# Two-layer conditioned transformer trunk with gated FFNs and an attention mixer

A Trainium2 kernel in Tile, and a series of changes to it. Each change is traced through the code, then its result is given.

The kernel runs six sublayers from `SUBS`: per layer an FFN, an attention mixer and a second FFN, each ending in `boundary`, which adds the gated residual and prepares the next norm. All weights and modulation matrices form one `stream`; `load_next` brings units into four `raw` buffers by DMA, and `pump` takes them in order, half a unit at a time. A weight half becomes a high and a low tile in the 23-slot `w4` tag, budgeted by `live`, and each product with it is three matmuls into PSUM. A `col` unit is reduced on VectorE into shift and scale, while a `gate` unit is accumulated into the single-buffered `gacc`, which `gate_bcast` sums over partitions with a matmul against `ones` and stores as `g` for `residual`. Tile dependencies order readers and writers, and a new tile of a tag waits until an earlier tile's last access has released a slot.

## The inputs

The reference program's inputs, by name, type and shape:

~~~text
x: float32 [1, 256, 1024]
c: float32 [1, 1024]
ada_w: float32 [2, 1024, 9216]
ada_b: float32 [2, 9216]
norm_g: float32 [2, 3, 1024]
ffn_wg: float32 [2, 2, 1024, 2816]
ffn_wu: float32 [2, 2, 1024, 2816]
ffn_wd: float32 [2, 2, 2816, 1024]
w_in: float32 [2, 1024, 2304]
qk_g: float32 [2, 2, 64]
lam_p: float32 [2, 4, 64]
subln_g: float32 [2, 128]
w_ba: float32 [2, 512, 1024]
w_bb: float32 [2, 512, 1024]
w_gate: float32 [2, 1024, 2048]
b_gate: float32 [2, 2048]
w_o: float32 [2, 1024, 1024]
final_g: float32 [1024]
~~~

## The kernel

This version passes the check below. Parts that the changes do not touch are left out, as marked.

~~~python
import math
import numpy as np
import concourse.bass as bass
from concourse import mybir
from concourse.masks import make_identity
F32 = mybir.dt.float32
F32R = mybir.dt.float32r
AF = mybir.ActivationFunctionType
ALU = mybir.AluOpType
AX = mybir.AxisListType
P = 128
D = 1024
S = 256
L = 2
F = 2816
NS = F // 256
NK = D // P
EPS = 1e-6
RAW_BUFS = 4
NSLOT = 23
RAW_BUFS = 4
NB2 = 12
TAIL = 3
def trunk(tc, a):
    nc = tc.nc
    with (
        tc.tile_pool(name="wp", bufs=1) as wp,
        tc.tile_pool(name="sb", bufs=1) as sb,
        tc.tile_pool(name="ps", bufs=1, space=bass.MemoryType.PSUM) as ps,
        tc.manual_schedule(),
    ):
        uid = [0]
        live = {"w": 0, "a": 0}
        cap_w = [NSLOT]
        def nm(s):
            uid[0] += 1
            return f"{s}_{uid[0]}"
        def gen(name="gen"):
            return ps.tile([P, 512], F32, tag="gen", bufs=4, name=nm(name))
        def accb(name="acc"):
            return ps.tile([P, 512], F32, tag="acc", bufs=4, name=nm(name))
        def b2(name, shape=(P, 512), dt=F32):
            return sb.tile(list(shape), dt, tag="b2", bufs=NB2, name=nm(name))
        def slot(name, shape, dt=F32, kind="a"):
            live[kind] += 1
            assert live["w"] + live["a"] <= NSLOT, (name, live)
            return wp.tile(list(shape), dt, tag="w4", bufs=NSLOT, name=nm(name))
        def free(n=1, kind="a"):
            live[kind] -= n
        def small(name, shape, bufs=6):
            return sb.tile(list(shape), F32, tag=f"sm{int(np.prod(shape[1:]))}", bufs=bufs, name=nm(name))
        def const(name, shape, dt=F32):
            return sb.tile(list(shape), dt, tag=name, bufs=1, name=name)
        def mm3(out, Lh, Ll, Rh, Rl, start, stop):
            nc.tensor.matmul(out, Lh, Rh, start=start, stop=False, skip_group_check=True)
            nc.tensor.matmul(out, Ll, Rh, start=False, stop=False, skip_group_check=True)
            nc.tensor.matmul(out, Lh, Rl, start=False, stop=stop, skip_group_check=True)
        cb = const("cb", [P, D])
        nc.sync.dma_start(cb, a["c"].broadcast_to([P, D]))
        h = [const(f"h{t}", [P, D]) for t in range(2)]
        for t in range(2):
            nc.sync.dma_start(h[t], a["x"][t * P:(t + 1) * P, :])
        ccol = const("ccol", [P, NK])
        abc = const("abc", [P, L, 3, 2, NK])
        ngc = const("ngc", [P, L, 3, NK])
        ident = const("ident", [P, P])
        make_identity(nc, ident)
        ones = const("ones", [P, P])
        nc.gpsimd.memset(ones, 1.0)
        mhalf = const("mhalf", [P, 8])
        nc.gpsimd.memset(mhalf, -0.5)
        def pow_half(out, in_):
            nc.gpsimd.tensor_tensor(out, in_, mhalf[:, 0:in_.shape[1]], op=ALU.pow)
        SUBS = [(l, s) for l in range(L) for s in range(3)]
        def cols(l, s):
            return [("col", l, s, w, u) for u in range(4) for w in (1, 0)]
        def gates(l, s):
            return [("gate", l, s, u) for u in range(4)]
        def weights(l, s):
            if s == 1:
                q = [("in", l, 0, 0), ("in", l, 0, 1), ("kv", l)]
                q += [("in", l, i, k) for i in (1, 2, 3) for k in range(2)]
                q += [("gt", l, j) for j in range(8)]
                q += [("wb", l, 0), ("wb", l, 1), ("wo", l, 0), ("wb", l, 2), ("wb", l, 3)]
                q += [("wo", l, j) for j in (1, 2, 3)]
                return q
            w = s // 2
            q = []
            for i in range(NS):
                q += [("gu", l, w, i, 0), ("gu", l, w, i, 1)]
                if i > 0:
                    q.append(("dn", l, w, i - 1))
            return q + [("dn", l, w, NS - 1)]
        ada_in = {
            (0, 0): gates(0, 0) + cols(0, 1) + gates(0, 1) + cols(0, 2)[:4],
            (0, 1): cols(0, 2)[4:],
            (0, 2): gates(0, 2) + cols(1, 0) + gates(1, 0),
            (1, 0): cols(1, 1) + gates(1, 1) + cols(1, 2),
            (1, 1): [],
            (1, 2): gates(1, 2),
        }
        stream = []
        for l, s in SUBS:
            w = weights(l, s)
            ad = list(ada_in[(l, s)])
            if (l, s) == (0, 0):
                c = cols(0, 0)
                g = [("gu", 0, 0, i, k) for k in range(2) for i in range(3)]
                stream += c[0:2] + g[0:2] + c[2:4] + g[2:3] + c[4:6] + g[3:5] + c[6:8] + g[5:6]
                w = [u for u in w if u not in g]
                lo, hi = 2, len(w) - 8
            elif s == 1:
                lo, hi = len(w) - 9, len(w) - 3
            else:
                lo, hi = 3, len(w) - 8
            n = len(ad)
            put = 0
            for i, u in enumerate(w):
                stream.append(u)
                want = n if i >= hi else (0 if i < lo else (i - lo + 1) * n // (hi - lo))
                while put < want:
                    stream.append(ad[put])
                    put += 1
        SRC = {
            "in": lambda u: a["w_in5"][u[1], u[2], u[3]],
            "kv": lambda u: a["w_kv"][u[1]],
            "gt": lambda u: a["w_gate"][u[1], u[2]],
            "wb": lambda u: a["w_b"][u[1], u[2]],
            "wo": lambda u: a["w_o"][u[1], u[2]],
            "gu": lambda u: a["w_gu"][u[1], u[2], u[3], u[4]],
            "dn": lambda u: a["w_d"][u[1], u[2], u[3]],
            "col": lambda u: a["ada_t"][u[1], u[2], u[3], u[4]],
            "gate": lambda u: a["ada_g"][u[1], u[2], u[3]],
        }
        raws = {}
        nload = [0]
        def load_next():
            if nload[0] < len(stream):
                u = stream[nload[0]]
                nload[0] += 1
                raw = wp.tile([P, 2048], F32, tag="raw", bufs=RAW_BUFS, name=nm("raw"))
                nc.sync.dma_start(raw, SRC[u[0]](u))
                raws[u] = raw
        mods = {}
        def mod_of(l, s):
            if (l, s) not in mods:
                mods[(l, s)] = {
                    "raw": [sb.tile([P, NK], F32, tag=f"mraw{w}", bufs=3, name=nm("mraw")) for w in range(2)],
                    "a": sb.tile([P, NK], F32, tag="ma", bufs=3, name=nm("ma")),
                    "sh": sb.tile([P, NK], F32, tag="msh", bufs=3, name=nm("msh")),
                }
            return mods[(l, s)]
        def ada_col(u, r, i):
            _, l, s, which, uu = u
            m = mod_of(l, s)
            col = m["raw"][which]
            k = 2 * uu + i
            nc.vector.tensor_tensor_reduce(r, r, cb, 1.0, 0.0, op0=ALU.mult, op1=ALU.add, accum_out=col[:, k:k + 1])
            if i == 1:
                k = slice(2 * uu, 2 * uu + 2)
                if which == 0:
                    nc.vector.tensor_tensor(m["sh"][:, k], col[:, k], abc[:, l, s, 0, k], op=ALU.add)
                else:
                    tmp = small("sc1", (P, 2))
                    nc.vector.tensor_tensor(tmp, col[:, k], abc[:, l, s, 1, k], op=ALU.add)
                    nc.vector.scalar_tensor_tensor(m["a"][:, k], tmp, 1.0, ngc[:, l, s, k], op0=ALU.add, op1=ALU.mult)
        def ada_gate(u, r, i):
            _, l, s, uu = u
            m = mod_of(l, s)
            if uu == 0 and i == 0:
                if owed:
                    gate_bcast(*owed[0])
                owed.append((l, s))
                m["gacc"] = sb.tile([P, D], F32, tag="gacc", bufs=1, name=nm("gacc"))
                nc.gpsimd.memset(m["gacc"], 0.0)
                nc.sync.dma_start(m["gacc"][0:1, :], a["ada_b_row"][l, s:s + 1, :])
            acc = m["gacc"]
            k = 2 * uu + i
            nc.vector.scalar_tensor_tensor(acc, r, ccol[:, k:k + 1], acc, op0=ALU.mult, op1=ALU.add)
        owed = []
        def gate_bcast(l, s):
            m = mods[(l, s)]
            if (l, s) not in owed:
                return
            owed.remove((l, s))
            m["g"] = sb.tile([P, D], F32, tag="gbc", bufs=1, name=nm("gbc"))
            for hf in range(2):
                bank = gen("gb")
                nc.tensor.matmul(bank, ones, m["gacc"][:, hf * 512:(hf + 1) * 512], start=True, stop=True)
                nc.scalar.mul(m["g"][:, hf * 512:(hf + 1) * 512], bank, 0.5)
        halves = {}
        pos = [0, 0]
        def pump(n=1):
            while n > 0 and pos[0] < len(stream):
                u = stream[pos[0]]
                isw = u[0] not in ("col", "gate")
                if isw and live["w"] + 2 > min(cap_w[0], NSLOT - live["a"]):
                    return False
                i = pos[1]
                r = raws[u][:, i * 1024:(i + 1) * 1024]
                if isw:
                    hi = slot("whi", (P, 1024), F32R, "w")
                    lo = slot("wlo", (P, 1024), F32R, "w")
                    nc.scalar.copy(hi, r)
                    nc.vector.tensor_tensor(lo, r, hi.bitcast(F32), op=ALU.subtract)
                    halves[u + (i,)] = (hi, lo)
                elif u[0] == "col":
                    ada_col(u, r, i)
                else:
                    ada_gate(u, r, i)
                n -= 1
                if i == 1:
                    pos[0] += 1
                    pos[1] = 0
                    del raws[u]
                    load_next()
                else:
                    pos[1] = 1
            return True
        def half(u, i):
            while u + (i,) not in halves:
                assert pump(1), (u, live)
            return halves[u + (i,)]
        def done(u, i, n=2):
            del halves[u + (i,)]
            free(2, "w")
            pump(n)
        class Norm:
            def __init__(self, t):
                self.t = t
                self.ssq = small("ssq", (P, 2))
            def square(self, hf):
                junk = b2("sq")
                nc.scalar.activation(junk, h[self.t][:, hf * 512:(hf + 1) * 512], AF.Square, scale=1.0 / 32.0,
                                     accum_out=self.ssq[:, hf:hf + 1])
            def stats(self):
                ms = small("ms", (P, 1))
                nc.vector.tensor_scalar(ms, self.ssq[:, 0:1], self.ssq[:, 1:2], EPS, op0=ALU.add, op1=ALU.add)
                self.rstd = small("rstd", (P, 1))
                pow_half(self.rstd, ms)
            def scale(self):
                self.xs = []
                for hf in range(2):
                    xs = b2("xs")
                    nc.vector.tensor_scalar(xs, h[self.t][:, hf * 512:(hf + 1) * 512], self.rstd[:, 0:1], None, op0=ALU.mult)
                    self.xs.append(xs)
            def transposes(self):
                self.banks = []
                for hf in range(2):
                    bank = gen("nt")
                    for i in range(4):
                        nc.tensor.transpose(bank[:, i * P:(i + 1) * P], self.xs[hf][:, i * P:(i + 1) * P], ident)
                    self.banks.append(bank)
            def modulate(self, l, s, nT):
                m = mods[(l, s)]
                nh, nl = nT
                tok = slice(self.t * P, (self.t + 1) * P)
                for hf in range(2):
                    bank = self.banks[hf]
                    for i in range(4):
                        k = hf * 4 + i
                        nc.scalar.activation(nh[:, k, tok], bank[:, i * P:(i + 1) * P], AF.Identity,
                                             bias=m["sh"][:, k:k + 1], scale=m["a"][:, k:k + 1])
                for hf in range(2):
                    bank = self.banks[hf]
                    nf = b2("nf")
                    for i in range(4):
                        k = hf * 4 + i
                        nc.vector.tensor_scalar(nf[:, i * P:(i + 1) * P], bank[:, i * P:(i + 1) * P],
                                                m["a"][:, k:k + 1], m["sh"][:, k:k + 1], op0=ALU.mult, op1=ALU.add)
                    kk = slice(hf * 4, hf * 4 + 4)
                    nc.vector.tensor_tensor(nl[:, kk, tok], nf.rearrange("p (k x) -> p k x", k=4),
                                            nh[:, kk, tok].bitcast(F32), op=ALU.subtract)
        def new_nT():
            return (sb.tile([P, NK, S], F32R, tag="nh", bufs=1, name=nm("nh")),
                    sb.tile([P, NK, S], F32R, tag="nl", bufs=1, name=nm("nl")))
        def residual(l, s, t, hf, acc):
            g = mods[(l, s)]["g"]
            x = slice(hf * 512, (hf + 1) * 512)
            tmp = b2("res")
            nc.vector.tensor_tensor(tmp, acc, g[:, x], op=ALU.mult)
            nc.vector.tensor_tensor(h[t][:, x], h[t][:, x], tmp, op=ALU.add)
        def boundary(i, acc, order0, order1, nT_next):
            l, s = SUBS[i]
            n = [Norm(0), Norm(1)]
            def run(t, order):
                for emit, hf in order:
                    emit()
                    if hf is not None:
                        residual(l, s, t, hf, acc[t][hf])
                        n[t].square(hf)
            run(0, order0)
            n[0].stats()
            n[0].scale()
            pump(1)
            cut = next(j for j, o in enumerate(order1) if o[1] is not None) + 1
            run(1, order1[:cut])
            if nT_next is not None:
                n[0].transposes()
                n[0].modulate(*SUBS[i + 1], nT_next)
            else:
                finish(n[0])
            run(1, order1[cut:])
            n[1].stats()
            n[1].scale()
            pump(2)
            if nT_next is None:
                finish(n[1])
            return n[1]
        def new_hT():
            return (sb.tile([P, 2, S], F32R, tag="hh", bufs=3, name=nm("hh")),
                    sb.tile([P, 2, S], F32R, tag="hl", bufs=3, name=nm("hl")))
        def tok_mm(bank, ncol, unit_of, nT, t, last):
            nh, nl = nT
            tok = slice(t * P, (t + 1) * P)
            for k in range(NK):
                u, i, c = unit_of(k)
                wh, wl = half(u, i)
                mm3(bank, nh[:, k, tok], nl[:, k, tok], wh[:, c:c + ncol], wl[:, c:c + ncol], k == 0, k == NK - 1)
                if last and (k == NK - 1 or unit_of(k + 1)[0:2] != (u, i)):
                    done(u, i, 0)
                if ncol * (k + 1) % 2048 == 0:
                    pump(1)
        def gate_up_mm(g, u, unit, nT, ks, drop=True):
            nh, nl = nT
            for k in ks:
                un, i = unit(k)
                wh, wl = half(un, i)
                for c in range(2):
                    for j, bank in ((0, g), (1, u)):
                        w = slice((k % 2) * 512 + j * 256 + c * P, (k % 2) * 512 + j * 256 + (c + 1) * P)
                        mm3(bank[:, c * 256:(c + 1) * 256], wh[:, w], wl[:, w], nh[:, k, :], nl[:, k, :],
                            k == 0 and c == 0, k == NK - 1)
                if k % 2 == 1:
                    done(un, i)
        def gate_up_act(g, u):
            hh, hl = new_hT()
            sg = b2("sg")
            nc.scalar.activation(sg, g, AF.Silu)
            nc.vector.tensor_tensor(sg, u, sg, op=ALU.mult)
            sv = sg.rearrange("p (c x) -> p c x", c=2)
            nc.scalar.copy(hh, sv)
            nc.vector.tensor_tensor(hl, sv, hh.bitcast(F32), op=ALU.subtract)
            return hh, hl
        def ffn(i, nT, norm1, first, nT_next):
            l, s = SUBS[i]
            w = s // 2
            acc = []
            hT = {}
            consts = None
            def down_mm(idx, t, hf, last):
                u = ("dn", l, w, idx)
                wh, wl = half(u, hf)
                hh, hl = hT[idx]
                tok = slice(t * P, (t + 1) * P)
                for c in range(2):
                    x = slice(c * 512, (c + 1) * 512)
                    mm3(acc[t][hf], hh[:, c, tok], hl[:, c, tok], wh[:, x], wl[:, x],
                        idx == 0 and c == 0, idx == NS - 1 and c == 1)
                if last is not None:
                    done(u, hf, last)
            def down(idx):
                if not acc:
                    acc.extend([[accb("dn") for _ in range(2)] for _ in range(2)])
                for hf in range(2):
                    down_mm(idx, 0, hf, None)
                    down_mm(idx, 1, hf, 2)
            if first is not None:
                for idx, x in enumerate(first()):
                    hT[idx] = x
                start = 3
                down(0)
                down(1)
            else:
                start = 1
                hts = []
                for t in range(2):
                    bank = accb("gu")
                    tok_mm(bank, 512, lambda k: (("gu", l, w, 0, k // 4), (k // 2) % 2, (k % 2) * 512), nT, t, t == 1)
                    if t == 0:
                        norm1.transposes()
                        norm1.modulate(l, s, nT)
                    sg = b2("sg", (P, 256))
                    nc.scalar.activation(sg, bank[:, 0:256], AF.Silu)
                    ht = b2("ht", (P, 256))
                    nc.vector.tensor_tensor(ht, bank[:, 256:512], sg, op=ALU.mult)
                    hts.append(ht)
            def unit(idx):
                return lambda k: (("gu", l, w, idx, k // 4), (k // 2) % 2)
            for idx in range(start, NS):
                g, u = gen("g"), gen("u")
                gate_up_mm(g, u, unit(idx), nT, range(4))
                if idx == 1:
                    tb = gen("tb")
                    for t in range(2):
                        for c in range(2):
                            nc.tensor.transpose(tb[:, c * 256 + t * P:c * 256 + (t + 1) * P], hts[t][:, c * P:(c + 1) * P], ident)
                    tv = tb.rearrange("p (c x) -> p c x", c=2)
                    hh, hl = new_hT()
                    nc.scalar.copy(hh, tv)
                    nc.vector.tensor_tensor(hl, tv, hh.bitcast(F32), op=ALU.subtract)
                    hT[0] = (hh, hl)
                gate_up_mm(g, u, unit(idx), nT, range(4, NK))
                hT[idx] = gate_up_act(g, u)
                if idx - 1 < NS - TAIL:
                    down(idx - 1)
                if idx == 6:
                    gate_bcast(l, s)
                    if s == 0:
                        consts = mixer_consts(l)
            T = list(range(NS - TAIL, NS))
            o0 = [(lambda hf=hf: down_mm(T[0], 0, hf, None), None) for hf in range(2)]
            for hf in range(2):
                for j in T[1:]:
                    o0.append((lambda j=j, hf=hf: down_mm(j, 0, hf, None), hf if j == T[-1] else None))
            o1 = []
            for hf in range(2):
                for j in T:
                    o1.append((lambda j=j, hf=hf: down_mm(j, 1, hf, 0), hf if j == T[-1] else None))
            return boundary(i, acc, o0, o1, nT_next), consts
        mc = {}
        def mixer_consts(l):
            if not mc:
                for name in ("cos", "sin"):
                    mc[name] = const(name, [P, 2, 64])
                    nc.sync.dma_start(mc[name], a[name])
                mc["dist"] = const("dist", [P, 2, S])
                nc.sync.dma_start(mc["dist"], a["dist"])
            cos, sin = mc["cos"], mc["sin"]
            g = sb.tile([P, 2, 64], F32, tag="qkg", bufs=1, name=nm("qkg"))
            nc.sync.dma_start(g.rearrange("p a b -> p (a b)"), a["qk_g"][l:l + 1, :].broadcast_to([P, P]))
            lp = sb.tile([P, 256], F32, tag="lp", bufs=1, name=nm("lp"))
            nc.sync.dma_start(lp, a["lam_p"][l:l + 1, :].broadcast_to([P, 256]))
            bg = sb.tile([P, 16], F32, tag="bg", bufs=1, name=nm("bg"))
            nc.sync.dma_start(bg, a["b_gate_col"][l])
            sg = sb.tile([P, 1], F32, tag="subg", bufs=1, name=nm("subg"))
            nc.sync.dma_start(sg, a["subln_col"][l])
            lam_init = 0.8 - 0.6 * float(np.exp(-0.3 * l))
            C, Sn = [], []
            for w in range(2):
                ct = sb.tile([P, 2, 64], F32, tag=f"ropec{w}", bufs=1, name=nm("ropec"))
                st = sb.tile([P, 2, 64], F32, tag=f"ropes{w}", bufs=1, name=nm("ropes"))
                for t in range(2):
                    nc.vector.tensor_tensor(ct[:, t, :], cos[:, t, :], g[:, w, :], op=ALU.mult)
                    gv = g[:, w, :].rearrange("p (s f i) -> p s f i", s=2, f=2)
                    sv = sin[:, t, :].rearrange("p (s f i) -> p s f i", s=2, f=2)
                    ov = st[:, t, :].rearrange("p (s f i) -> p s f i", s=2, f=2)
                    for f in range(2):
                        nc.vector.tensor_tensor(ov[:, :, f, :], sv[:, :, f, :], gv[:, :, 1 - f, :], op=ALU.mult)
                C.append(ct)
                Sn.append(st)
            lv = lp.rearrange("p (a b d) -> p a b d", a=2, b=2)
            pr = b2("lpr", (P, 2, 64))
            nc.vector.tensor_tensor(pr, lv[:, :, 0, :], lv[:, :, 1, :], op=ALU.mult)
            ls = small("ls", (P, 2))
            nc.vector.tensor_reduce(ls, pr, axis=AX.X, op=ALU.add)
            nc.vector.tensor_scalar(bg, bg, 0.5, None, op0=ALU.mult)
            nc.vector.tensor_scalar(sg, sg, 1.0 - lam_init, None, op0=ALU.mult)
            def lam():
                le = small("le", (P, 2))
                nc.scalar.activation(le, ls, AF.Exp)
                nlam = sb.tile([P, 1], F32, tag="nlam", bufs=1, name=nm("nlam"))
                lt = small("lt", (P, 1))
                nc.vector.tensor_tensor(lt, le[:, 0:1], le[:, 1:2], op=ALU.subtract)
                nc.vector.tensor_scalar(nlam, lt, lam_init, -1.0, op0=ALU.add, op1=ALU.mult)
                return nlam
            return C, Sn, bg, sg, lam
        def mixer(i, nT, norm1, consts, nT_next):
            l = SUBS[i][0]
            nh, nl = nT
            dist = mc["dist"]
            C, Sn, bg, subg, lam = consts
            cap_w[0] = 12
            def proj(name, t):
                idx = {"qa": 0, "qd": 1, "kd": 2, "vd": 3}[name]
                bank = accb("pj")
                tok_mm(bank, 512, lambda k: (("in", l, idx, k // 4), (k // 2) % 2, (k % 2) * 512), nT, t, t == 1)
                return bank
            def proj_kv(t):
                bank = gen("kv")
                tok_mm(bank[:, 0:256], 256, lambda k: (("kv", l), k // 4, (k % 4) * 256), nT, t, t == 1)
                return bank
            def head_rstd(src, nheads):
                n = nheads * 64
                sq = b2("hsq", (P, n))
                nc.scalar.activation(sq, src, AF.Square, scale=0.125)
                ms = small("hms", (P, nheads))
                nc.vector.tensor_reduce(ms, sq.rearrange("p (h d) -> p h d", d=64), axis=AX.X, op=ALU.add)
                nc.vector.tensor_scalar(ms, ms, EPS, None, op0=ALU.add)
                r = small("hr", (P, nheads))
                pow_half(r, ms)
                return r
            def rope(src, nheads, w, t):
                n = nheads * 64
                sv = src.rearrange("p (h s f i) -> p h s f i", s=2, f=2, i=16)
                ct = C[w][:, t, :].rearrange("p (h d) -> p h d", h=1).broadcast_to([P, nheads, 64])
                st = Sn[w][:, t, :].rearrange("p (h s f i) -> p h s f i", h=1, s=2, f=2)
                q1 = b2("q1", (P, n))
# ... lines 499 to 502 left out
                for f in range(2):
                    nc.vector.tensor_tensor(q2v[:, :, :, f, :], sv[:, :, :, 1 - f, :],
                                            st[:, :, :, f, :].broadcast_to([P, nheads, 2, 16]), op=ALU.mult)
                return q1, q2
            def to_T(src, dst, t, n):
                bank = gen("tt")
                for i in range(n):
                    nc.tensor.transpose(bank[:, i * P:(i + 1) * P], src[:, i * P:(i + 1) * P], ident)
                nc.scalar.copy(dst[:, 0:n, t * P:(t + 1) * P], bank[:, 0:n * P].rearrange("p (k x) -> p k x", k=n))
            st = {"qsc": {}, "qr": {}, "kr": {}}
            kaT = sb.tile([P, 1, S], F32, tag="kaT", bufs=1, name=nm("kaT"))
            va = sb.tile([P, 2, P], F32, tag="va", bufs=1, name=nm("va"))
            def post_q(t, bank):
                r = head_rstd(bank, 8)
                q1, q2 = rope(bank, 8, 0, t)
                qr = b2("qr")
                nc.vector.tensor_tensor(qr.rearrange("p (j v d) -> p v j d", v=2, d=64),
                                        q1.rearrange("p (v j d) -> p v j d", v=2, d=64),
                                        q2.rearrange("p (v j d) -> p v j d", v=2, d=64), op=ALU.add)
                sc = sb.tile([P, 2, 4], F32, tag="qsc", bufs=2, name=nm("qsc"))
                nc.vector.tensor_scalar(sc, r.rearrange("p (v j) -> p v j", v=2), 0.125, None, op0=ALU.mult)
                st["qsc"][t], st["qr"][t] = sc, qr
            def post_kv(t, bank):
                r = head_rstd(bank[:, 0:P], 2)
                q1, q2 = rope(bank[:, 0:P], 2, 1, t)
                nc.vector.tensor_tensor(q1, q1, q2, op=ALU.add)
                nc.scalar.copy(va[:, t, :], bank[:, P:256])
                kr = b2("kr", (P, P))
                for v in range(2):
                    nc.vector.tensor_scalar(kr[:, v * 64:(v + 1) * 64], q1[:, v * 64:(v + 1) * 64], r[:, v:v + 1], None, op0=ALU.mult)
                st["kr"][t] = kr
# ... lines 534 to 556 left out
            def a_norm(jj, t):
                for v in range(2):
                    p = probs[jj, v, t]
                    rs = small("rs", (P, 2))
                    nc.vector.reciprocal(rs, sums[jj, v, t])
                    for i in range(2):
                        x = slice(i * 256, (i + 1) * 256)
                        nc.vector.tensor_scalar(p[:, x], p[:, x], rs[:, i:i + 1], None, op0=ALU.mult)
            pTs = {}
            def a_T(jj, i):
                for v in range(2):
                    bank = gen("pt")
                    for t in range(2):
                        for c in range(2):
                            nc.tensor.transpose(bank[:, c * 256 + t * P:c * 256 + (t + 1) * P],
                                                probs[jj, v, t][:, i * 256 + c * P:i * 256 + (c + 1) * P], ident)
                    pT = b2("pT")
                    nc.scalar.copy(pT, bank)
                    pTs[i, v] = pT
# ... lines 576 to 590 left out
            def qk_copy(bank):
                src = b2("qk")
                nc.scalar.copy(src, bank)
                return src
# ... lines 595 to 619 left out
            def b_norm(hd):
                for t in range(2):
                    x, sm = xs[hd, t]
                    rs = small("rs", (P, 2))
                    nc.vector.reciprocal(rs, sm)
                    c1 = small("c1", (P, 1))
                    nc.vector.tensor_tensor(c1, rs[:, 1:2], st["nlam"], op=ALU.mult)
                    nc.vector.tensor_scalar(x[:, 256:512], x[:, 256:512], c1[:, 0:1], None, op0=ALU.mult)
                    nc.vector.scalar_tensor_tensor(x[:, 0:256], x[:, 0:256], rs[:, 0:1], x[:, 256:512], op0=ALU.mult, op1=ALU.add)
            def b_T(hd):
                bank = gen("wt")
                for t in range(2):
                    for c in range(2):
                        nc.tensor.transpose(bank[:, c * 256 + t * P:c * 256 + (t + 1) * P], xs[hd, t][0][:, c * P:(c + 1) * P], ident)
                if hd % 2 == 0:
                    wTs["pair"] = slot("wT", (P, 2, 2, S))
                wTs[hd] = wTs["pair"][:, hd % 2]
                nc.scalar.copy(wTs[hd], bank.rearrange("p (c x) -> p c x", c=2))
# ... lines 638 to 653 left out
            def b_outT(t):
# ... lines 655 to 665 left out
                nf = b2("onf")
                nc.vector.tensor_scalar(nf, bank, subg[:, 0:1], None, op0=ALU.mult)
                nv = nf.rearrange("p (h x) -> p h x", h=4)
                oH, oL = st["od"]
# ... lines 670 to 673 left out
            def gate_mm(j, hf):
                if hf == 0:
                    gbank[j] = accb("gt")
                bank = gbank[j]
                for k in range(hf * 4, hf * 4 + 4):
                    wh, wl = half(("gt", l, j), hf)
                    for b in range(2):
                        w = slice((k % 4) * 256 + b * P, (k % 4) * 256 + (b + 1) * P)
                        mm3(bank[:, b * 256:(b + 1) * 256], wh[:, w], wl[:, w], nh[:, k, :], nl[:, k, :],
                            k == 0 and b == 0, k == NK - 1)
                done(("gt", l, j), hf, 1)
                if hf == 1:
                    if j % 2 == 0:
                        gts["pair"] = slot("gt", (P, 2, 2, S))
                    gt = gts["pair"][:, j % 2]
                    for b in range(2):
                        nc.scalar.activation(gt[:, b, :], bank[:, b * 256:(b + 1) * 256], AF.Tanh,
                                             bias=bg[:, b * 8 + j:b * 8 + j + 1], scale=0.5)
                    gts[j] = gt
            qa = [proj("qa", 0), None]
            norm1.transposes()
            norm1.modulate(l, 1, nT)
            kv = [proj_kv(0), None]
            st["nlam"] = lam()
# ... lines 698 to 777 left out
            def merge(jj):
# ... lines 779 to 789 left out
                for j2 in range(2):
# ... lines 791 to 795 left out
                    nc.vector.tensor_tensor(m[:, j2, 1, :], mv[:, 0, :], m[:, j2, 0, :].bitcast(F32), op=ALU.subtract)
                    ms_.append(m[:, j2])
                free(1)
            acc = []
            def wo(u, t, hf, last):
                if not acc:
                    acc.extend([[accb("wo") for _ in range(2)] for _ in range(2)])
                un = ("wo", l, u)
                tok = slice(t * P, (t + 1) * P)
                wh, wl = half(un, hf)
                for i in range(2):
                    k = u * 2 + i
                    x = slice(i * 512, (i + 1) * 512)
                    mm3(acc[t][hf], ms_[k][:, 0, tok], ms_[k][:, 1, tok], wh[:, x], wl[:, x], k == 0, k == 7)
                if last is not None:
                    done(un, hf, last)
            merge(0)
            merge(1)
            cap_w[0] = NSLOT
            for hf in range(2):
                wo(0, 0, hf, None)
# ... lines 817 to 819 left out
            free(4)
            o0 = [(lambda hf=hf: wo(1, 0, hf, None), None) for hf in range(2)]
            for hf in range(2):
                for u in (2, 3):
                    o0.append((lambda u=u, hf=hf: wo(u, 0, hf, None), hf if u == 3 else None))
            o1 = []
            for hf in range(2):
                for u in (1, 2, 3):
                    o1.append((lambda u=u, hf=hf: wo(u, 1, hf, 0), hf if u == 3 else None))
            n1 = boundary(i, acc, o0, o1, nT_next)
            free(4)
            return n1
        fin = {}
        def finish(n):
            if "g" not in fin:
                fin["g"] = sb.tile([P, D], F32, tag="gacc", bufs=1, name=nm("fgb"))
                nc.sync.dma_start(fin["g"], a["final_g"].broadcast_to([P, D]))
            for hf in range(2):
                x = slice(hf * 512, (hf + 1) * 512)
                y = b2("y")
                nc.vector.tensor_tensor(y, n.xs[hf], fin["g"][:, x], op=ALU.mult)
                nc.sync.dma_start(a["out"][n.t * P:(n.t + 1) * P, x], y)
        def first(nT):
            nh, nl = nT
            banks = [[accb("g0"), accb("u0")] for _ in range(2)] + [[gen("g0"), gen("u0")]]
            def mod_k(u):
                pump(4)
                m = mods[(0, 0)]
                nf = b2("nf", (P, 2, S))
                for i in range(2):
                    k = 2 * u + i
                    src = xsT[k // 4][:, k % 4, :]
                    nc.scalar.activation(nh[:, k, :], src, AF.Identity, bias=m["sh"][:, k:k + 1], scale=m["a"][:, k:k + 1])
                    nc.vector.tensor_scalar(nf[:, i, :], src, m["a"][:, k:k + 1], m["sh"][:, k:k + 1], op0=ALU.mult, op1=ALU.add)
                kk = slice(2 * u, 2 * u + 2)
                nc.vector.tensor_tensor(nl[:, kk, :], nf, nh[:, kk, :].bitcast(F32), op=ALU.subtract)
            def go(sl, u):
                g, ub = banks[sl]
                for k in (2 * u, 2 * u + 1):
                    un, i = ("gu", 0, 0, sl, k // 4), (k // 2) % 2
                    wh, wl = half(un, i)
                    for c in range(2):
                        for j, bank in ((0, g), (1, ub)):
                            w = slice((k % 2) * 512 + j * 256 + c * P, (k % 2) * 512 + j * 256 + (c + 1) * P)
                            mm3(bank[:, c * 256:(c + 1) * 256], wh[:, w], wl[:, w], nh[:, k, :], nl[:, k, :],
                                k == 0 and c == 0, k == NK - 1)
                done(un, i, 0)
            mod_k(0)
            pump(4)
            go(0, 0)
            go(1, 0)
            mod_k(1)
            go(0, 1)
            go(1, 1)
            pump(2)
            go(2, 0)
            go(2, 1)
            mod_k(2)
            free(1)
            pump(4)
            go(0, 2)
            go(1, 2)
            mod_k(3)
            free(1)
            go(0, 3)
            hTs = [gate_up_act(*banks[0])]
            go(1, 3)
            hTs.append(gate_up_act(*banks[1]))
            pump(2)
            go(2, 2)
            go(2, 3)
            hTs.append(gate_up_act(*banks[2]))
            pump(4)
            return hTs
        for _ in range(RAW_BUFS):
            load_next()
        nc.sync.dma_start(ccol, a["c_col"])
        nc.sync.dma_start(abc, a["ada_b_col"])
        nc.sync.dma_start(ngc, a["norm_g_col"])
        nc.scalar.activation(cb, cb, AF.Silu)
        nT = new_nT()
        xsT = [slot("xsT", (P, 4, S)) for _ in range(2)]
        for t in range(2):
            n = Norm(t)
            n.square(0)
            n.square(1)
            n.stats()
            n.scale()
            n.transposes()
            for hf in range(2):
                nc.scalar.copy(xsT[hf][:, :, t * P:(t + 1) * P], n.banks[hf].rearrange("p (k x) -> p k x", k=4))
        nc.scalar.activation(ccol, ccol, AF.Silu)
        norm1 = None
        consts = None
        for i, (l, s) in enumerate(SUBS):
            nxt = new_nT() if i + 1 < len(SUBS) else None
            if s == 1:
                norm1 = mixer(i, nT, norm1, consts, nxt)
            else:
                norm1, consts = ffn(i, nT, norm1, (lambda nT=nT: first(nT)) if i == 0 else None, nxt)
            nT = nxt
def _tables():
    pos = np.arange(S)
    row = (pos // 64 - (S // 64) // 2).astype(np.float32)
    col = (pos % 64 - 32).astype(np.float32)
    e = np.arange(0, 32, 2, dtype=np.float32) / np.float32(32)
    inv = (np.float32(1.0) / np.power(np.float32(10000.0), e, dtype=np.float32)).astype(np.float32)
    ar = (row[:, None] * inv).astype(np.float32).astype(np.float64)
    ac = (col[:, None] * inv).astype(np.float32).astype(np.float64)
    cos = np.concatenate([np.cos(ar), np.cos(ar), np.cos(ac), np.cos(ac)], 1).astype(np.float32)
    sin = np.concatenate([-np.sin(ar), np.sin(ar), -np.sin(ac), np.sin(ac)], 1).astype(np.float32)
    dist = np.abs(pos[:, None] - pos[None, :]).astype(np.float32)
    def tiles(v):
        return np.ascontiguousarray(v.reshape(2, P, -1).transpose(1, 0, 2))
    return {"cos": tiles(cos), "sin": tiles(sin), "dist": tiles(dist)}
def _layout(x, c, ada_w, ada_b, norm_g, ffn_wg, ffn_wu, ffn_wd, w_in, qk_g, lam_p, subln_g, w_ba, w_bb, w_gate, b_gate,
            w_o, final_g):
    o = {}
    def put(name, v):
        o[name] = np.ascontiguousarray(v)
    put("x", x[0])
    put("c", c)
    put("c_col", c.reshape(NK, P).T)
    ab = ada_b.reshape(L, 3, 3, D)
    put("ada_b_col", ab[:, :, 0:2].reshape(L, 3, 2, NK, P).transpose(4, 0, 1, 2, 3))
    put("ada_b_row", ab[:, :, 2])
    put("norm_g_col", norm_g.reshape(L, 3, NK, P).transpose(3, 0, 1, 2))
    aw = ada_w.reshape(L, D, 3, 3, D)
    put("ada_t", aw[:, :, :, 0:2].reshape(L, D, 3, 2, 4, 2, P).transpose(0, 2, 3, 4, 6, 5, 1).reshape(L, 3, 2, 4, P, 2048))
# ... lines 949 to 959 left out
    put("w_o", w_o.reshape(L, 4, 2, P, 2, 512).transpose(0, 1, 3, 4, 2, 5).reshape(L, 4, P, 2048))
    put("qk_g", qk_g.reshape(L, P))
    put("lam_p", lam_p.reshape(L, 256))
    put("subln_col", subln_g.reshape(L, P, 1))
# ... lines 964 to 967 left out
def kernel(**inputs):
# ... lines 969 to 974 left out
    for name, v in data.items():
        arrays[f"in_{name}_dram"] = v
        aps[name] = nc.dram_tensor(f"in_{name}_dram", v.shape, mybir.dt.from_np(v.dtype), kind="ExternalInput").ap()
    aps["out"] = nc.dram_tensor("out_0_dram", (S, D), F32, kind="ExternalOutput").ap()
# ... lines 979 to 983 left out
~~~

## The check

Each version is built for the chip and then run in the instruction-level simulator with its race detector on. The run must end, and the outputs must be finite and agree with the reference within bounds. A version can fail by a data race (a PSUM bank conflict among them), a semaphore race, a deadlock, NaN or inf, wrong values, a read of memory that it has not written, or a refusal by the build. The simulator fills memory that was never written with NaN and refuses most reads of bytes that still belong to an earlier tile. Tile gives a tile its slot at its first write; tiles of one tag take their slots in the order in which the code first writes them, while other ready work may be reordered; a deadlock over slots is found when the kernel is built.

## Change 1, to the kernel above

~~~diff
--- before.py
+++ after.py
@@ -92,11 +92,11 @@
                     q.append(("dn", l, w, i - 1))
             return q + [("dn", l, w, NS - 1)]
         ada_in = {
-            (0, 0): gates(0, 0) + cols(0, 1) + gates(0, 1) + cols(0, 2)[:4],
-            (0, 1): cols(0, 2)[4:],
+            (0, 0): gates(0, 0) + cols(0, 1) + gates(0, 1),
+            (0, 1): cols(0, 2),
             (0, 2): gates(0, 2) + cols(1, 0) + gates(1, 0),
-            (1, 0): cols(1, 1) + gates(1, 1) + cols(1, 2),
-            (1, 1): [],
+            (1, 0): cols(1, 1) + gates(1, 1) + cols(1, 2)[:4],
+            (1, 1): cols(1, 2)[4:],
             (1, 2): gates(1, 2),
         }
         stream = []
@@ -110,7 +110,7 @@
                 w = [u for u in w if u not in g]
                 lo, hi = 2, len(w) - 8
             elif s == 1:
-                lo, hi = len(w) - 9, len(w) - 3
+                lo, hi = 6, len(w) - 8
             else:
                 lo, hi = 3, len(w) - 8
             n = len(ad)
@@ -300,6 +300,7 @@
                 n[0].modulate(*SUBS[i + 1], nT_next)
             else:
                 finish(n[0])
+            pump(1)
             run(1, order1[cut:])
             n[1].stats()
             n[1].scale()
@@ -318,9 +319,7 @@
                 wh, wl = half(u, i)
                 mm3(bank, nh[:, k, tok], nl[:, k, tok], wh[:, c:c + ncol], wl[:, c:c + ncol], k == 0, k == NK - 1)
                 if last and (k == NK - 1 or unit_of(k + 1)[0:2] != (u, i)):
-                    done(u, i, 0)
-                if ncol * (k + 1) % 2048 == 0:
-                    pump(1)
+                    done(u, i)
         def gate_up_mm(g, u, unit, nT, ks, drop=True):
             nh, nl = nT
             for k in ks:
@@ -347,7 +346,6 @@
             w = s // 2
             acc = []
             hT = {}
-            consts = None
             def down_mm(idx, t, hf, last):
                 u = ("dn", l, w, idx)
                 wh, wl = half(u, hf)
@@ -404,10 +402,8 @@
                 hT[idx] = gate_up_act(g, u)
                 if idx - 1 < NS - TAIL:
                     down(idx - 1)
-                if idx == 6:
+                if idx == (6 if l == 0 else 4):
                     gate_bcast(l, s)
-                    if s == 0:
-                        consts = mixer_consts(l)
             T = list(range(NS - TAIL, NS))
             o0 = [(lambda hf=hf: down_mm(T[0], 0, hf, None), None) for hf in range(2)]
             for hf in range(2):
@@ -417,7 +413,7 @@
             for hf in range(2):
                 for j in T:
                     o1.append((lambda j=j, hf=hf: down_mm(j, 1, hf, 0), hf if j == T[-1] else None))
-            return boundary(i, acc, o0, o1, nT_next), consts
+            return boundary(i, acc, o0, o1, nT_next)
         mc = {}
         def mixer_consts(l):
             if not mc:
@@ -681,7 +677,7 @@
                         w = slice((k % 4) * 256 + b * P, (k % 4) * 256 + (b + 1) * P)
                         mm3(bank[:, b * 256:(b + 1) * 256], wh[:, w], wl[:, w], nh[:, k, :], nl[:, k, :],
                             k == 0 and b == 0, k == NK - 1)
-                done(("gt", l, j), hf, 1)
+                done(("gt", l, j), hf)
                 if hf == 1:
                     if j % 2 == 0:
                         gts["pair"] = slot("gt", (P, 2, 2, S))
@@ -916,7 +912,11 @@
             if s == 1:
                 norm1 = mixer(i, nT, norm1, consts, nxt)
             else:
-                norm1, consts = ffn(i, nT, norm1, (lambda nT=nT: first(nT)) if i == 0 else None, nxt)
+                norm1 = ffn(i, nT, norm1, (lambda nT=nT: first(nT)) if i == 0 else None, nxt)
+                if s == 0:
+                    pass
+            if i + 1 < len(SUBS) and SUBS[i + 1][1] == 1:
+                consts = mixer_consts(SUBS[i + 1][0])
             nT = nxt
 def _tables():
     pos = np.arange(S)
~~~

The change redistributes the `ada_in` units, alters where and how often `pump` runs, calls `gate_bcast` at `idx` 4 in the second layer, and moves `mixer_consts` out of `ffn` into the main loop. Two things are to be checked: whether all four gate units of a sublayer are accumulated in `gacc` before its `gate_bcast`, and whether `mixer_consts` writes its single-buffered tiles before `mixer` reads them.

For sublayer (1, 2) `ada_in` is `gates(1, 2)`, spread with `lo, hi = 3, len(w) - 8`, that is 3 and 25. `want` is `(i - 2) * 4 // 22`, which first reaches 1, 2, 3 and 4 at i = 8, 13, 19 and 24, so the four gate units follow weight units 8, 13, 19 and 24. At `idx` 4 the broadcast stands after `down(3)`, whose weight is unit 13. `pump` keeps stream order and refuses a weight half when `live["w"] + 2` exceeds 23, so at most eleven halves lie ahead: units 14 to 18 and the first half of 19.

The third gate unit is behind the refused half. `gate_bcast(1, 2)` therefore reads a `gacc` holding at most k = 0 to 3 of eight `ccol` blocks. The later blocks are added to a tile already read, and `residual` uses the partial `g` on the final output.

`mixer_consts` is issued at the end of iterations 0 and 3, and `mixer` runs in the iteration after each. That place holds, but the output is wrong.

Verdict: it gives wrong values.

Result: the version gave wrong values.

~~~text
output 0 (1, 256, 1024): relative error 3.403e-01 (under 2e-2 is asked for); farthest at (0, 48, 339): -19.387697219848633 for 8.037201881408691
~~~

## Change 2, to the kernel above

~~~diff
--- before.py
+++ after.py
@@ -92,11 +92,11 @@
                     q.append(("dn", l, w, i - 1))
             return q + [("dn", l, w, NS - 1)]
         ada_in = {
-            (0, 0): gates(0, 0) + cols(0, 1) + gates(0, 1) + cols(0, 2)[:4],
-            (0, 1): cols(0, 2)[4:],
+            (0, 0): gates(0, 0) + cols(0, 1) + gates(0, 1),
+            (0, 1): cols(0, 2),
             (0, 2): gates(0, 2) + cols(1, 0) + gates(1, 0),
-            (1, 0): cols(1, 1) + gates(1, 1) + cols(1, 2),
-            (1, 1): [],
+            (1, 0): cols(1, 1) + gates(1, 1) + cols(1, 2)[:4],
+            (1, 1): cols(1, 2)[4:],
             (1, 2): gates(1, 2),
         }
         stream = []
@@ -110,7 +110,7 @@
                 w = [u for u in w if u not in g]
                 lo, hi = 2, len(w) - 8
             elif s == 1:
-                lo, hi = len(w) - 9, len(w) - 3
+                lo, hi = 6, len(w) - 8
             else:
                 lo, hi = 3, len(w) - 8
             n = len(ad)
@@ -300,6 +300,7 @@
                 n[0].modulate(*SUBS[i + 1], nT_next)
             else:
                 finish(n[0])
+            pump(1)
             run(1, order1[cut:])
             n[1].stats()
             n[1].scale()
@@ -318,9 +319,7 @@
                 wh, wl = half(u, i)
                 mm3(bank, nh[:, k, tok], nl[:, k, tok], wh[:, c:c + ncol], wl[:, c:c + ncol], k == 0, k == NK - 1)
                 if last and (k == NK - 1 or unit_of(k + 1)[0:2] != (u, i)):
-                    done(u, i, 0)
-                if ncol * (k + 1) % 2048 == 0:
-                    pump(1)
+                    done(u, i)
         def gate_up_mm(g, u, unit, nT, ks, drop=True):
             nh, nl = nT
             for k in ks:
@@ -417,7 +416,7 @@
             for hf in range(2):
                 for j in T:
                     o1.append((lambda j=j, hf=hf: down_mm(j, 1, hf, 0), hf if j == T[-1] else None))
-            return boundary(i, acc, o0, o1, nT_next), consts
+            return boundary(i, acc, o0, o1, nT_next)
         mc = {}
         def mixer_consts(l):
             if not mc:
@@ -681,7 +680,7 @@
                         w = slice((k % 4) * 256 + b * P, (k % 4) * 256 + (b + 1) * P)
                         mm3(bank[:, b * 256:(b + 1) * 256], wh[:, w], wl[:, w], nh[:, k, :], nl[:, k, :],
                             k == 0 and b == 0, k == NK - 1)
-                done(("gt", l, j), hf, 1)
+                done(("gt", l, j), hf)
                 if hf == 1:
                     if j % 2 == 0:
                         gts["pair"] = slot("gt", (P, 2, 2, S))
@@ -916,7 +915,11 @@
             if s == 1:
                 norm1 = mixer(i, nT, norm1, consts, nxt)
             else:
-                norm1, consts = ffn(i, nT, norm1, (lambda nT=nT: first(nT)) if i == 0 else None, nxt)
+                norm1 = ffn(i, nT, norm1, (lambda nT=nT: first(nT)) if i == 0 else None, nxt)
+                if s == 0:
+                    pass
+            if i + 1 < len(SUBS) and SUBS[i + 1][1] == 1:
+                consts = mixer_consts(SUBS[i + 1][0])
             nT = nxt
 def _tables():
     pos = np.arange(S)
~~~

The change redistributes the `ada_in` units, alters where and how often `pump` runs, and adds a `mixer_consts` call in the main loop while the call inside `ffn` remains. Two things are to be checked: whether the tiles of both `mixer_consts` calls can pass through their `bufs=1` slots in turn, and whether `gacc` holds all four gate units when `gate_bcast` runs at `idx == 6`.

`mixer_consts` runs at `idx == 6` when s is 0, and again after that `ffn` returns. The first call's tuple goes to `ffn`'s local `consts`, which is no longer returned, so every access to its `qkg`, `lp`, `bg`, `subg`, `ropec` and `ropes` tiles lies inside that call. The second call's writes come later and find released slots. Layer 1's first call follows layer 0's `mixer`, the last reader of the second set.

The gates of (0, 0) end behind unit 6 of 27, and `down(5)` is unit 13. Those of (0, 2) end behind unit 8, and those of (1, 0) in the (0, 2) stream. The tight case is (1, 2): units 8, 13, 19 and 24, against `down(5)` on 19. No changed line takes an `a` slot, and each `done` of the loop pumps up to two halves for one freed, so 22 slots are full by the end of `idx` 1. Before `down(5)` they hold 19 to 23 and half of 24. The first `done` of 19 pumps the rest of 24 and half the last gate unit; the second pumps its other half. All eight blocks precede the broadcast.

Verdict: it passes the check.

Result: the version passed the check.

## Change 3, to the kernel above

This one passes the check and is taken as given; a later change starts from it.

~~~diff
--- before.py
+++ after.py
@@ -92,11 +92,11 @@
                     q.append(("dn", l, w, i - 1))
             return q + [("dn", l, w, NS - 1)]
         ada_in = {
-            (0, 0): gates(0, 0) + cols(0, 1) + gates(0, 1) + cols(0, 2)[:4],
-            (0, 1): cols(0, 2)[4:],
+            (0, 0): gates(0, 0) + cols(0, 1),
+            (0, 1): gates(0, 1) + cols(0, 2),
             (0, 2): gates(0, 2) + cols(1, 0) + gates(1, 0),
-            (1, 0): cols(1, 1) + gates(1, 1) + cols(1, 2),
-            (1, 1): [],
+            (1, 0): cols(1, 1) + gates(1, 1),
+            (1, 1): cols(1, 2),
             (1, 2): gates(1, 2),
         }
         stream = []
@@ -110,7 +110,7 @@
                 w = [u for u in w if u not in g]
                 lo, hi = 2, len(w) - 8
             elif s == 1:
-                lo, hi = len(w) - 9, len(w) - 3
+                lo, hi = 3, len(w) - 4
             else:
                 lo, hi = 3, len(w) - 8
             n = len(ad)
@@ -173,7 +173,7 @@
                 owed.append((l, s))
                 m["gacc"] = sb.tile([P, D], F32, tag="gacc", bufs=1, name=nm("gacc"))
                 nc.gpsimd.memset(m["gacc"], 0.0)
-                nc.sync.dma_start(m["gacc"][0:1, :], a["ada_b_row"][l, s:s + 1, :])
+                nc.scalar.dma_start(m["gacc"][0:1, :], a["ada_b_row"][l, s:s + 1, :])
             acc = m["gacc"]
             k = 2 * uu + i
             nc.vector.scalar_tensor_tensor(acc, r, ccol[:, k:k + 1], acc, op0=ALU.mult, op1=ALU.add)
@@ -319,8 +319,8 @@
                 mm3(bank, nh[:, k, tok], nl[:, k, tok], wh[:, c:c + ncol], wl[:, c:c + ncol], k == 0, k == NK - 1)
                 if last and (k == NK - 1 or unit_of(k + 1)[0:2] != (u, i)):
                     done(u, i, 0)
-                if ncol * (k + 1) % 2048 == 0:
-                    pump(1)
+                if k in ((3, 7) if ncol == 512 else (7,)):
+                    pump(2)
         def gate_up_mm(g, u, unit, nT, ks, drop=True):
             nh, nl = nT
             for k in ks:
@@ -404,10 +404,12 @@
                 hT[idx] = gate_up_act(g, u)
                 if idx - 1 < NS - TAIL:
                     down(idx - 1)
-                if idx == 6:
+                if idx == 4 and s == 0:
+                    consts = mixer_loads(l)
+                if idx == 7:
                     gate_bcast(l, s)
                     if s == 0:
-                        consts = mixer_consts(l)
+                        consts = mixer_consts(l, consts)
             T = list(range(NS - TAIL, NS))
             o0 = [(lambda hf=hf: down_mm(T[0], 0, hf, None), None) for hf in range(2)]
             for hf in range(2):
@@ -419,22 +421,25 @@
                     o1.append((lambda j=j, hf=hf: down_mm(j, 1, hf, 0), hf if j == T[-1] else None))
             return boundary(i, acc, o0, o1, nT_next), consts
         mc = {}
-        def mixer_consts(l):
+        def mixer_loads(l):
             if not mc:
                 for name in ("cos", "sin"):
                     mc[name] = const(name, [P, 2, 64])
-                    nc.sync.dma_start(mc[name], a[name])
+                    nc.scalar.dma_start(mc[name], a[name])
                 mc["dist"] = const("dist", [P, 2, S])
-                nc.sync.dma_start(mc["dist"], a["dist"])
+                nc.scalar.dma_start(mc["dist"], a["dist"])
+            g = sb.tile([P, 2, 64], F32, tag="qkg", bufs=1, name=nm("qkg"))
+            nc.scalar.dma_start(g.rearrange("p a b -> p (a b)"), a["qk_g"][l:l + 1, :].broadcast_to([P, P]))
+            lp = sb.tile([P, 256], F32, tag="lp", bufs=1, name=nm("lp"))
+            nc.scalar.dma_start(lp, a["lam_p"][l:l + 1, :].broadcast_to([P, 256]))
+            bg = sb.tile([P, 16], F32, tag="bg", bufs=1, name=nm("bg"))
+            nc.scalar.dma_start(bg, a["b_gate_col"][l])
+            sg = sb.tile([P, 1], F32, tag="subg", bufs=1, name=nm("subg"))
+            nc.scalar.dma_start(sg, a["subln_col"][l])
+            return g, lp, bg, sg
+        def mixer_consts(l, loaded):
+            g, lp, bg, sg = loaded
             cos, sin = mc["cos"], mc["sin"]
-            g = sb.tile([P, 2, 64], F32, tag="qkg", bufs=1, name=nm("qkg"))
-            nc.sync.dma_start(g.rearrange("p a b -> p (a b)"), a["qk_g"][l:l + 1, :].broadcast_to([P, P]))
-            lp = sb.tile([P, 256], F32, tag="lp", bufs=1, name=nm("lp"))
-            nc.sync.dma_start(lp, a["lam_p"][l:l + 1, :].broadcast_to([P, 256]))
-            bg = sb.tile([P, 16], F32, tag="bg", bufs=1, name=nm("bg"))
-            nc.sync.dma_start(bg, a["b_gate_col"][l])
-            sg = sb.tile([P, 1], F32, tag="subg", bufs=1, name=nm("subg"))
-            nc.sync.dma_start(sg, a["subln_col"][l])
             lam_init = 0.8 - 0.6 * float(np.exp(-0.3 * l))
             C, Sn = [], []
             for w in range(2):
@@ -470,7 +475,7 @@
             nh, nl = nT
             dist = mc["dist"]
             C, Sn, bg, subg, lam = consts
-            cap_w[0] = 12
+            cap_w[0] = 14
             def proj(name, t):
                 idx = {"qa": 0, "qd": 1, "kd": 2, "vd": 3}[name]
                 bank = accb("pj")
@@ -681,7 +686,7 @@
                         w = slice((k % 4) * 256 + b * P, (k % 4) * 256 + (b + 1) * P)
                         mm3(bank[:, b * 256:(b + 1) * 256], wh[:, w], wl[:, w], nh[:, k, :], nl[:, k, :],
                             k == 0 and b == 0, k == NK - 1)
-                done(("gt", l, j), hf, 1)
+                done(("gt", l, j), hf, 1 + hf)
                 if hf == 1:
                     if j % 2 == 0:
                         gts["pair"] = slot("gt", (P, 2, 2, S))
@@ -833,7 +838,7 @@
         def finish(n):
             if "g" not in fin:
                 fin["g"] = sb.tile([P, D], F32, tag="gacc", bufs=1, name=nm("fgb"))
-                nc.sync.dma_start(fin["g"], a["final_g"].broadcast_to([P, D]))
+                nc.scalar.dma_start(fin["g"], a["final_g"].broadcast_to([P, D]))
             for hf in range(2):
                 x = slice(hf * 512, (hf + 1) * 512)
                 y = b2("y")
@@ -893,9 +898,9 @@
             return hTs
         for _ in range(RAW_BUFS):
             load_next()
-        nc.sync.dma_start(ccol, a["c_col"])
-        nc.sync.dma_start(abc, a["ada_b_col"])
-        nc.sync.dma_start(ngc, a["norm_g_col"])
+        nc.scalar.dma_start(ccol, a["c_col"])
+        nc.scalar.dma_start(abc, a["ada_b_col"])
+        nc.scalar.dma_start(ngc, a["norm_g_col"])
         nc.scalar.activation(cb, cb, AF.Silu)
         nT = new_nT()
         xsT = [slot("xsT", (P, 4, S)) for _ in range(2)]
~~~

## Change 4, on top of change 3

~~~diff
--- before.py
+++ after.py
@@ -141,6 +141,8 @@
                 raw = wp.tile([P, 2048], F32, tag="raw", bufs=RAW_BUFS, name=nm("raw"))
                 nc.sync.dma_start(raw, SRC[u[0]](u))
                 raws[u] = raw
+                if u[0] == "gate" and u[3] == 0:
+                    gate_start(u[1], u[2])
         mods = {}
         def mod_of(l, s):
             if (l, s) not in mods:
@@ -167,17 +169,18 @@
         def ada_gate(u, r, i):
             _, l, s, uu = u
             m = mod_of(l, s)
-            if uu == 0 and i == 0:
-                if owed:
-                    gate_bcast(*owed[0])
-                owed.append((l, s))
-                m["gacc"] = sb.tile([P, D], F32, tag="gacc", bufs=1, name=nm("gacc"))
-                nc.gpsimd.memset(m["gacc"], 0.0)
-                nc.scalar.dma_start(m["gacc"][0:1, :], a["ada_b_row"][l, s:s + 1, :])
             acc = m["gacc"]
             k = 2 * uu + i
             nc.vector.scalar_tensor_tensor(acc, r, ccol[:, k:k + 1], acc, op0=ALU.mult, op1=ALU.add)
         owed = []
+        def gate_start(l, s):
+            if owed:
+                gate_bcast(*owed[0])
+            owed.append((l, s))
+            m = mod_of(l, s)
+            m["gacc"] = sb.tile([P, D], F32, tag="gacc", bufs=1, name=nm("gacc"))
+            nc.gpsimd.memset(m["gacc"], 0.0)
+            nc.scalar.dma_start(m["gacc"][0:1, :], a["ada_b_row"][l, s:s + 1, :])
         def gate_bcast(l, s):
             m = mods[(l, s)]
             if (l, s) not in owed:
~~~

The change moves the `gacc` allocation, memset, bias load and owed `gate_bcast` from `ada_gate` into `gate_start`, called when `load_next` loads a sublayer's first gate unit. Two things are to be checked: whether the sublayer in `owed[0]` has all its gate units accumulated when `gate_start` broadcasts it, and whether the `gen`, `gbc` and `gacc` slots taken there are released by code already issued.

Four initial `load_next` calls, then one per finished unit, keep loading four units ahead, so `gate_start` runs when `pump` finishes the unit four places before a first gate unit. The first gate unit of (1, 0) follows weight 20 of (0, 2), and its start comes just after weight 18; the gates of (0, 2) ended behind weight 8. The start of (1, 1) comes at weight 17 of (1, 0); the gates of (1, 0) ended in the stream before. (0, 2) and (1, 2) start at weights 1 and 5 of their own streams, with every earlier gate unit further back. (0, 1) starts at weight 1 of its stream, beyond the eleven halves reachable before `idx == 7` has broadcast (0, 0).

The two `gb` matmuls, the last readers of the old `gacc`, are issued earlier or, if still owed, by `gate_start` directly before the memset, so the slot waits only on issued code. In the FFN loop `gen` holds the current `g` and `u`; the preceding pair was read in `gate_up_act`, which leaves two of four banks. The old `gbc` was last read by the preceding sublayer's `residual`, already issued.

Verdict: it passes the check.

Result: the version passed the check.

## Change 5, on top of change 2

~~~diff
--- before.py
+++ after.py
@@ -92,11 +92,11 @@
                     q.append(("dn", l, w, i - 1))
             return q + [("dn", l, w, NS - 1)]
         ada_in = {
-            (0, 0): gates(0, 0) + cols(0, 1) + gates(0, 1),
-            (0, 1): cols(0, 2),
+            (0, 0): gates(0, 0) + cols(0, 1) + gates(0, 1) + cols(0, 2)[:4],
+            (0, 1): cols(0, 2)[4:],
             (0, 2): gates(0, 2) + cols(1, 0) + gates(1, 0),
-            (1, 0): cols(1, 1) + gates(1, 1) + cols(1, 2)[:4],
-            (1, 1): cols(1, 2)[4:],
+            (1, 0): cols(1, 1) + gates(1, 1) + cols(1, 2),
+            (1, 1): [],
             (1, 2): gates(1, 2),
         }
         stream = []
@@ -168,21 +168,14 @@
             _, l, s, uu = u
             m = mod_of(l, s)
             if uu == 0 and i == 0:
-                if owed:
-                    gate_bcast(*owed[0])
-                owed.append((l, s))
                 m["gacc"] = sb.tile([P, D], F32, tag="gacc", bufs=1, name=nm("gacc"))
                 nc.gpsimd.memset(m["gacc"], 0.0)
                 nc.sync.dma_start(m["gacc"][0:1, :], a["ada_b_row"][l, s:s + 1, :])
             acc = m["gacc"]
             k = 2 * uu + i
             nc.vector.scalar_tensor_tensor(acc, r, ccol[:, k:k + 1], acc, op0=ALU.mult, op1=ALU.add)
-        owed = []
         def gate_bcast(l, s):
             m = mods[(l, s)]
-            if (l, s) not in owed:
-                return
-            owed.remove((l, s))
             m["g"] = sb.tile([P, D], F32, tag="gbc", bufs=1, name=nm("gbc"))
             for hf in range(2):
                 bank = gen("gb")
@@ -346,7 +339,6 @@
             w = s // 2
             acc = []
             hT = {}
-            consts = None
             def down_mm(idx, t, hf, last):
                 u = ("dn", l, w, idx)
                 wh, wl = half(u, hf)
@@ -403,10 +395,8 @@
                 hT[idx] = gate_up_act(g, u)
                 if idx - 1 < NS - TAIL:
                     down(idx - 1)
-                if idx == 6:
+                if idx == (6 if l == 0 else 4):
                     gate_bcast(l, s)
-                    if s == 0:
-                        consts = mixer_consts(l)
             T = list(range(NS - TAIL, NS))
             o0 = [(lambda hf=hf: down_mm(T[0], 0, hf, None), None) for hf in range(2)]
             for hf in range(2):
~~~

The change restores the earlier `ada_in` split, removes the `owed` list, leaves `mixer_consts` only in the main loop, and calls `gate_bcast` at `idx` 4 in the second layer. Two things are to be checked: whether each `gate_bcast` reads its `gacc` before `ada_gate` first writes the next one in the single slot, and whether all four gate units are accumulated by each `gate_bcast`.

In `ffn` for (0, 2), 16 modulation units are spread over weights 3 to 24, and the first unit of `gates(1, 0)` follows weight 20, behind 33 units or 66 halves. By `tok_mm` at least 4 halves are in, its four `done` calls pump 8, and `idx` 1 to 4 pump 12 each: 60. On this count at most 11 weight halves are live, so none is refused. The four in `gate_up_mm` at `idx` 5 reach 68. So `ada_gate` issues the new `gacc` memset before `gate_up_act` of `idx` 5, while `gate_bcast(0, 2)` stands at `idx` 6.

The memset needs the one slot, held by the (0, 2) tile until the `gb` matmuls. With `tc.manual_schedule()` read as keeping each engine in code order, these stand behind `down(5)`, which reads `hl` of `idx` 5. That `hl` stands on VectorE behind the `scalar_tensor_tensor` that waits for the memset. The Trainium skill's PSUM page gives VectorE a strict FIFO and matmuls program order, so the circle is closed.

At the second place, `idx` 4 in (1, 2) has two of four gate units, behind weights 8 and 13. The build stops before that could give wrong values.

Verdict: it deadlocks.

Result: the version deadlocked.

~~~text
DeadlockException: Deadlock detected!
Tile gacc_912_5134 (needed by I-5135, InstMemset from kernel.py::172) is waiting for a slot of tag 'gacc' of pool 'sb' (bufs=1); all of that tag's slots are held by gacc_780_4290.
If the tiles on a line above must be live at the same time, raise bufs= for their tag or give some of them another tag.
  line 972, in kernel: with _tile.TileContext(nc) as tc:
~~~
